# A change to a kernel

A Trainium2 kernel in Tile for eight cores. Each change is traced through the code before it is run; then its result is given, and at the end why.

## The inputs

From the reference program:

~~~python
D_MODEL = 1024
BATCH = 1
SEQ = 1024
DEPTH = 1
HEAD_DIM = 64
N_Q_HEADS = 8
N_KV_HEADS = 2
Q_PER_KV = N_Q_HEADS // N_KV_HEADS
ATTN_WIDTH = N_Q_HEADS * HEAD_DIM
KV_WIDTH = N_KV_HEADS * HEAD_DIM
ROPE_PAIRS = HEAD_DIM // 4
ROPE_THETA = 10000.0
Q_BLOCK = 128
POOL_WINDOWS = (2, 4, 8, 16)
N_POOL_GROUPS = len(POOL_WINDOWS)
POOL_WIDTH = D_MODEL - ATTN_WIDTH
POOL_GROUP_DIM = POOL_WIDTH // N_POOL_GROUPS
MIX_WIDTH = ATTN_WIDTH + POOL_WIDTH
IN_WIDTH = ATTN_WIDTH + 2 * KV_WIDTH + POOL_WIDTH
D_FF = ((8 * D_MODEL // 3 + 255) // 256) * 256
GRID_W = 64
EPS = 1e-6
kernel_name = "hybrid_gqa_axialrope_multiscale_pool_swiglu"
_drawn_inputs = setup_float32
def setup_float32(seed: int = 0) -> dict:
    key = jax.random.key(0)
    ks = jax.random.split(key, 14)
    f32 = jnp.float32
    def nrm(k, shape, fan_in):
        return jax.random.normal(k, shape, f32) * fan_in ** -0.5
    def gain(k, shape):
        return 1.0 + 0.05 * jax.random.normal(k, shape, f32)
    res_scale = (2 * DEPTH) ** -0.5
    return {
        "x": jax.random.normal(ks[0], (BATCH, SEQ, D_MODEL), f32),
        "norm1_g": gain(ks[1], (DEPTH, D_MODEL)),
        "w_in": nrm(ks[2], (DEPTH, D_MODEL, IN_WIDTH), D_MODEL),
        "q_norm_g": gain(ks[3], (DEPTH, HEAD_DIM)),
        "k_norm_g": gain(ks[4], (DEPTH, HEAD_DIM)),
        "pool_w": nrm(ks[5], (DEPTH, N_POOL_GROUPS, POOL_GROUP_DIM, POOL_GROUP_DIM), POOL_GROUP_DIM),
        "pool_b": 0.02 * jax.random.normal(ks[6], (DEPTH, N_POOL_GROUPS, POOL_GROUP_DIM), f32),
        "pool_scale": gain(ks[7], (DEPTH, POOL_WIDTH)),
        "w_out": nrm(ks[8], (DEPTH, MIX_WIDTH, D_MODEL), MIX_WIDTH) * res_scale,
        "norm2_g": gain(ks[9], (DEPTH, D_MODEL)),
        "w_gate": nrm(ks[10], (DEPTH, D_MODEL, D_FF), D_MODEL),
        "w_up": nrm(ks[11], (DEPTH, D_MODEL, D_FF), D_MODEL),
        "w_down": nrm(ks[12], (DEPTH, D_FF, D_MODEL), D_FF) * res_scale,
    }
def setup_float32(seed=0):
    import zlib
    import numpy as np
    out = dict(_drawn_inputs(seed))
    spreads = {}
    factors = {'q_norm_g': 8.0, 'k_norm_g': 8.0, 'pool_b': 5.816, 'pool_scale': 2.678, 'norm2_g': 3.146}
    for name, (base, spread) in spreads.items():
        noise = np.random.default_rng([zlib.crc32(name.encode()), seed]).standard_normal(out[name].shape)
        drawn = base * np.exp(spread * noise) if base else spread * noise
        out[name] = __import__('jax').numpy.asarray(drawn.astype(out[name].dtype))
    for name, factor in factors.items():
        out[name] = (out[name] * factor).astype(out[name].dtype)
    return out
def setup_inputs():
    return {k: jnp.asarray(v).astype(jnp.bfloat16) for k, v in setup_float32(0).items()}
~~~

## The kernel

This version passes the check below.

~~~python
import numpy as np
from concourse import bass, mybir
from concourse.masks import make_identity
from concourse.libnrt import PhysicalAddress, get_dma_mask_from_physical, logical_to_physical_core_id
BF = mybir.dt.bfloat16
F32 = mybir.dt.float32
ALU = mybir.AluOpType
ACTF = mybir.ActivationFunctionType
AX = mybir.AxisListType
EPS = 1e-6
D = 1024
FH = 1408
NF = 11
WINDOWS = (2, 4, 8, 16)
GROUPS = [list(range(8))]
def input_shard_spec():
    return {
        "x": (None, ("core_a", "core_b", "hbm"), None),
        "w_gate": (None, None, "hbm"),
        "w_up": (None, None, "hbm"),
    }
def _rope_tables():
    t = np.arange(1024)
    row = (t // 64).astype(np.float64)
    col = (t % 64).astype(np.float64)
    inv = 10000.0 ** (-np.arange(16) / 16.0)
    ar, ac = row[:, None] * inv, col[:, None] * inv
    cos = np.concatenate([np.cos(ar), np.cos(ar), np.cos(ac), np.cos(ac)], 1)
    sin = np.concatenate([-np.sin(ar), np.sin(ar), -np.sin(ac), np.sin(ac)], 1)
    return np.concatenate([cos, sin], 1).astype(np.float32)
def _pool_tables():
    S = 1024
    full = np.zeros((4, S, S), np.float64)
    for g, w in enumerate(WINDOWS):
        for t in range(S):
            lo, hi = max(t - w // 2, 0), min(t - w // 2 + w, S)
            full[g, lo:hi, t] += 1.0 / (hi - lo)
            full[g, t, t] -= 1.0
    main = np.zeros((8, 128, 4, 128))
    halo = np.zeros((8, 128, 4, 128))
    for r in range(8):
        o = slice(r * 128, r * 128 + 128)
        for g in range(4):
            main[r, :, g] = full[g, o, o]
            if r > 0:
                halo[r, (r - 1) * 16 + 8 : r * 16, g] = full[g, r * 128 - 8 : r * 128, o]
            if r < 7:
                halo[r, (r + 1) * 16 : (r + 1) * 16 + 8, g] = full[g, r * 128 + 128 : r * 128 + 136, o]
    return np.concatenate([main, halo], 2).reshape(8 * 128, 1024)
def kernel(tc, ins, outs):
    import ml_dtypes
    nc = tc.nc
    out = outs[0]
    x, w_in, w_out = ins["x"], ins["w_in"], ins["w_out"]
    w_gate, w_up, w_down = ins["w_gate"], ins["w_up"], ins["w_down"]
    rope_d = nc.inline_tensor(_rope_tables(), name="rope_table")
    pool_d = nc.inline_tensor(_pool_tables().astype(ml_dtypes.bfloat16), name="pool_table")
    with tc.sbuf_pool(name="const", bufs=1) as cp, tc.psum_pool(name="psx", bufs=1) as psx, tc.psum_pool(name="pss", bufs=2) as pss, tc.psum_pool(
        name="psm", bufs=4
    ) as psm:
        def tl(shape, dt, name):
            return cp.tile(shape, dt, name=name)
        POOL = [mybir.EngineType.Pool]
        def arms():
            for arm in tc.SwitchCoreId(POOL, n=256):
                rank = arm.logical % 8
                phys = [
                    logical_to_physical_core_id(arm.logical - rank + i, arm.node_id_4, trn_type="TRN2")
                    for i in range(8)
                ]
                assert phys[rank] == arm.pa.phys
                yield rank, phys
        def send(moves, sm=None):
            cc.remote_dma_fused(
                [
                    bass.RemoteDMATransfer(
                        dma_engine_mask=mask,
                        pieces=[
                            (
                                [src],
                                [
                                    bass.Dst(
                                        dst,
                                        rid=PhysicalAddress.from_phys(ph).rid,
                                        pnc=PhysicalAddress.from_phys(ph).pnc,
                                        write_sem=(sm or own[0]).sem,
                                    )
                                ],
                            )
                            for dst, src in pieces
                        ],
                    )
                    for ph, mask, pieces, *own in moves
                ]
            )
        def all_masks(rank, phys):
            taken, res = 0, {}
            order = sorted(range(8), key=lambda i: bin(get_dma_mask_from_physical(phys[rank], phys[i])).count("1"))
            for i in order:
                free = get_dma_mask_from_physical(phys[rank], phys[i]) & ~taken
                mine = [e for e in range(16) if free >> e & 1][:2]
                assert len(mine) == 2
                res[i] = sum(1 << e for e in mine)
                taken |= res[i]
            return res
        def to_all(pieces_of, sm, acquire):
            for rank, phys in arms():
                masks = all_masks(rank, phys)
                send([(phys[i], masks[i], pieces_of(rank)) for i in range(8)], sm)
            cc.wait_inc(sm, 16, acquire=acquire)
        def dies(rank, phys):
            near = [i for i in range(8) if get_dma_mask_from_physical(phys[rank], phys[i]) == 0xFFFF]
            far = [i for i in range(8) if i not in near]
            assert len(near) == 4 and rank in near
            return near, far
        def to_dies(pieces_of, sems, acquires):
            for rank, phys in arms():
                near, other = dies(rank, phys)
                slot = near.index(rank)
                moves, taken = [], 0
                for far, to in ((1, other), (0, near)):
                    for i in to:
                        free = get_dma_mask_from_physical(phys[rank], phys[i]) & ~taken
                        mine = [e for e in range(16) if free >> e & 1][:2]
                        assert len(mine) == 2
                        mask = sum(1 << e for e in mine)
                        taken |= mask
                        moves.append((phys[i], mask, pieces_of(far, slot), sems[far]))
                send(moves)
            for far in range(2):
                cc.wait_inc(sems[far], 8, acquire=acquires[far])
        def to_pair(dst, src, sm):
            for rank, phys in arms():
                m = get_dma_mask_from_physical(phys[rank], phys[rank ^ 1])
                assert m == 0xFFFF
                send([(phys[rank ^ 1], m, [(dst, src)])], sm)
            cc.wait_inc(sm, 16, acquire=[dst])
        def to_zero(dst_of, src, sm, acquire):
            for rank, phys in arms():
                if rank:
                    m = get_dma_mask_from_physical(phys[rank], phys[0])
                    send([(phys[0], m, [(dst_of(rank), src)])], sm)
                else:
                    n = sum(bin(get_dma_mask_from_physical(phys[i], phys[0])).count("1") for i in range(1, 8))
                    cc.wait_inc(sm, n, acquire=acquire)
        x_t = [tl([128, 512], BF, f"x_t{c}") for c in range(2)]
        wkv = tl([128, 8, 256], BF, "wkv")
        wq = [tl([128, 8, 256], BF, f"wq{g}") for g in range(2)]
        wu = [tl([128, 8, 256], BF, f"wu{g}") for g in range(2)]
        wo = tl([128, 8, D], BF, "wo")
        wg = tl([128, 8, FH], BF, "wg")
        wup = tl([128, 8, FH], BF, "wup")
        wd = tl([128, 2 * NF, D], BF, "wd")
        g_row = [tl([8, 128], BF, f"g_row{i}") for i in range(2)]
        qk_g = tl([128, 2, 64], BF, "qk_g")
        rope = tl([128, 2, 64], F32, "rope")
        ptab = tl([128, 2, 4, 128], BF, "ptab")
        pw = tl([128, 4, 128], BF, "pw")
        pbs_row = tl([8, 128], BF, "pbs_row")
        kT_all = [tl([128, 4, 2, 128], BF, f"kT_all{d}") for d in range(2)]
        v_all = [tl([128, 4, 130], BF, f"v_all{d}") for d in range(2)]
        halo = tl([128, 512], BF, "halo")
        h2T = [tl([128, n, 128], BF, f"h2T{i}") for i, n in enumerate((4, 2, 2))]
        h2P = tl([128, 8, 128], BF, "h2P")
        actT = tl([128, NF, 128], BF, "actT")
        actS = tl([128, NF, 128], BF, "actS")
        actP = tl([128, NF, 128], BF, "actP")
        rbc = tl([128, 128], F32, "rbc")
        rbcP = tl([128, 128], F32, "rbcP")
        gath = wq + wu
        def after(load, *others):
            for o in others:
                tc.add_manual_dep(
                    load.ins,
                    o.ins.name,
                    mybir.DependencyInfo(mybir.DependencyClass.Sync, mybir.DependencyReason.DATA),
                    reason="hold the load",
                )
            return load
        def late(i, o):
            tc.add_manual_dep(
                i.ins,
                o.ins.name,
                mybir.DependencyInfo(mybir.DependencyClass.NoSync, mybir.DependencyReason.DATA),
                reason="issue order",
            )
            return i
        w_in_v = w_in[0].rearrange("(k p) n -> p k n", p=128)
        for c in range(2):
            nc.sync.dma_start(out=x_t[c][:], in_=x[0, :, 512 * c : 512 * c + 512])
        nc.scalar.dma_start(out=g_row[0][:], in_=ins["norm1_g"][0, :].rearrange("(a b) -> a b", a=8))
        nc.scalar.preload_act_table_set("natural_log_exp_and_others")
        nc.sync.dma_start(out=wkv[:], in_=w_in_v[:, :, 512:768])
        pid_s = nc.sync.partition_id()
        nc.sync.dma_start(
            out=rope[:].rearrange("p a b -> p (a b)"), in_=rope_d[bass.ds(pid_s * 128, 128), :]
        )
        for g in range(2):
            nc.sync.dma_start(out=wq[g][:], in_=w_in_v[:, :, 256 * g : 256 * g + 256])
        nc.sync.dma_start(out=wu[0][:], in_=w_in_v[:, :, 768:1024])
        ident = tl([128, 128], BF, "ident")
        identf = tl([128, 128], F32, "identf")
        make_identity(nc, ident[:])
        nc.gpsimd.dma_start(out=qk_g[:, 1, :], in_=ins["k_norm_g"][0:1, :].broadcast_to([128, 64]))
        nc.gpsimd.dma_start(out=qk_g[:, 0, :], in_=ins["q_norm_g"][0:1, :].broadcast_to([128, 64]))
        nc.gpsimd.dma_start(out=g_row[1][:], in_=ins["norm2_g"][0, :].rearrange("(a b) -> a b", a=8))
        make_identity(nc, identf[:])
        warm_t = tl([128, 512], BF, "warm_t")
        eps_t = tl([128, 1], F32, "eps_t")
        qT = tl([128, 8, 128], BF, "qT")
        v_own = tl([128, 130], BF, "v_own")
        nc.vector.memset(warm_t[:].bitcast(F32), 0.0)
        nc.vector.memset(eps_t[:], EPS)
        ones2 = float(np.frombuffer(np.array([0x3F803F80], np.uint32).tobytes(), np.float32)[0])
        def fill(eng, ap, v):
            eng.memset(ap.bitcast(F32), v)
        for d in range(2):
            fill(nc.vector, kT_all[d][64:128, :, :, :].rearrange("p a b c -> p (a b c)"), ones2)
        fill(nc.vector, qT[64:128, :, :].rearrange("p a b -> p (a b)"), 0.0)
        nc.gpsimd.memset(v_own[:], 1.0)
        seq = tc.keep_in_program_order
        def mm(*a, **k):
            return seq(nc.tensor.matmul(*a, **k))
        def tr(*a):
            return seq(nc.tensor.transpose(*a))
        def warm(n):
            w = pss.tile([128, 512], F32, name="warm", tag="s1")
            for i in range(n):
                mm(w[:], warm_t[:, 0:128], warm_t[:], start=True, stop=True)
        warm(5)
        def rsqrt(dst, src, scale, bias, nm):
            ln = tl(list(src.shape), F32, nm)
            nc.scalar.activation(out=ln[:], in_=src, func=ACTF.Ln, scale=scale, bias=bias)
            return nc.scalar.activation(out=dst, in_=ln[:], func=ACTF.Exp, scale=-0.5)
        cc_cm = tc.collective(
            replica_groups=GROUPS,
            shared_outs=[t[0:64, :, :, :] for t in kT_all]
            + [t[:] for t in v_all]
            + [halo[:], h2P[:], rbcP[:]],
            sems=5,
        )
        cc = cc_cm.__enter__()
        sem = cc.sems
        gcol = [tl([128, 8], F32, f"gcol{i}") for i in range(2)]
        def put_gain(i):
            gps = psm.tile([128, 8], BF, name="gps", tag="mm")
            tr(gps[:], g_row[i][:], ident[0:8, 0:8])
            nc.vector.tensor_copy(gcol[i][:], gps[:])
        put_gain(0)
        def transposed(dst, src_of, gain):
            for j, (a, n) in enumerate(((0, 4), (4, 2), (6, 2))):
                tp = psm.tile([128, n, 128], BF, name="tp", tag="mm")
                for i in range(n):
                    tr(tp[:, i, :], src_of(a + i), ident[:])
                if j < 2:
                    last = nc.vector.tensor_mul(
                        dst[j][:], tp[:], gain[:, a : a + n].unsqueeze(2).broadcast_to([128, n, 128])
                    )
                else:
                    for i in range(n):
                        nc.scalar.activation(
                            out=dst[j][:, i, :], in_=tp[:, i, :], func=ACTF.Copy, scale=gain[:, a + i : a + i + 1]
                        )
            return last
        def block(t, k):
            return t[0][:, k, :] if k < 4 else t[(k - 2) // 2][:, k % 2, :]
        xT = [tl([128, n, 128], BF, f"xT{i}") for i, n in enumerate((4, 2, 2))]
        xt_ins = transposed(xT, lambda k: x_t[k // 4][:, k % 4 * 128 : k % 4 * 128 + 128], gcol[0])
        warm(2)
        junk = tl([128, D], BF, "junk")
        ss1 = tl([128, 2], F32, "ss1")
        for c in range(2):
            nc.scalar.activation(
                out=junk[:, 512 * c : 512 * c + 512], in_=x_t[c][:], func=ACTF.Square, accum_out=ss1[:, c : c + 1]
            )
        ms1 = tl([128, 1], F32, "ms1")
        late(nc.vector.tensor_add(ms1[:], ss1[:, 0:1], ss1[:, 1:2]), xt_ins)
        rstd1 = tl([128, 1], F32, "rstd1")
        rsqrt(rstd1[:], ms1[:], 1.0 / D, eps_t[:], "ln1")
        epsb = tl([128, 1], F32, "epsb")
        late(nc.vector.tensor_scalar(epsb[:], ms1[:], EPS / D, EPS * EPS, ALU.mult, ALU.add), xt_ins)
        tabA = tl([128, 2, 64], F32, "tabA")
        tabB = tl([128, 2, 64], F32, "tabB")
        for i in (1, 0):
            late(nc.vector.tensor_mul(tabA[:, i, :], rope[:, 0, :], qk_g[:, i, :]), xt_ins)
            for pr in range(2):
                ov = tabB[:, i, :].rearrange("p (h a b) -> p h a b", h=2, a=2)[:, :, pr, :]
                sv = rope[:, 1, :].rearrange("p (h a b) -> p h a b", h=2, a=2)[:, :, pr, :]
                gv = qk_g[:, i, :].rearrange("p (h a b) -> p h a b", h=2, a=2)[:, :, 1 - pr, :]
                late(nc.vector.tensor_mul(ov, sv, gv), xt_ins)
        def norm_rope(ps, nh, ti, dst, nm, act_after=None, dve_after=None, red_after=None):
            sq = tl([128, nh, 64], F32, nm + "sq")
            psv = ps.rearrange("p (h d) -> p h d", h=nh)
            i = nc.scalar.activation(out=sq[:], in_=psv, func=ACTF.Square)
            if act_after:
                late(i, act_after)
            t1 = tl([128, nh, 64], F32, nm + "t1")
            i = nc.vector.tensor_mul(t1[:], psv, tabA[:, ti : ti + 1, :].broadcast_to([128, nh, 64]))
            if dve_after:
                late(i, dve_after)
            ss = tl([128, nh], F32, nm + "ss")
            i = nc.vector.tensor_reduce(ss[:], sq[:], AX.X, ALU.add)
            if red_after:
                late(i, red_after)
            ex = rsqrt(ss[:], ss[:], 1.0 / 64, epsb[:], nm + "ln")
            t2 = tl([128, nh, 64], F32, nm + "t2")
            t2v = t2[:].rearrange("p h (f a b) -> p h f a b", f=2, a=2)
            pv = psv.rearrange("p h (f a b) -> p h f a b", f=2, a=2)
            tv = (
                tabB[:, ti : ti + 1, :]
                .broadcast_to([128, nh, 64])
                .rearrange("p h (f a b) -> p h f a b", f=2, a=2)
            )
            for pr in range(2):
                i = nc.vector.tensor_mul(t2v[:, :, :, pr, :], pv[:, :, :, 1 - pr, :], tv[:, :, :, pr, :])
                if red_after:
                    late(i, red_after)
            nc.vector.tensor_add(t1[:], t1[:], t2[:])
            return ex, nc.vector.tensor_mul(dst, t1[:], ss[:].unsqueeze(2).broadcast_to([128, nh, 64]))
        def proj_in(ps, w):
            for k in range(8):
                mm(ps, block(xT, k), w[:, k, :], start=(k == 0), stop=(k == 7), skip_group_check=True)
        kv_ps = psm.tile([128, 256], F32, name="kv_ps", tag="mm")
        proj_in(kv_ps[:], wkv)
        kT_own = tl([64, 2, 128], BF, "kT_own")
        k_rot = tl([128, 2, 64], BF, "k_rot")
        k_exp, k_last = norm_rope(kv_ps[:, 0:128], 2, 1, k_rot[:], "k")
        v_ins = nc.scalar.activation(
            out=v_own[:].rearrange("p (g d) -> p g d", g=2)[:, :, 0:64],
            in_=kv_ps[:, 128:256].rearrange("p (g d) -> p g d", g=2),
            func=ACTF.Copy,
            scale=rstd1[:],
        )
        late(v_ins, k_exp)
        q_ps = [psm.tile([128, 256], F32, name="q_ps", tag="mm") for g in range(2)]
        proj_in(q_ps[0][:], wq[0])
        warm(2)
        ktp = psm.tile([64, 2, 128], BF, name="ktp", tag="mm")
        for g in range(2):
            tr(ktp[:, g, :], k_rot[:, g, :], ident[:])
        hold = k_copy = nc.vector.tensor_copy(kT_own[:], ktp[:])
        to_dies(
            lambda far, sl: [(v_all[far][:, sl, :], v_own[:]), (kT_all[far][0:64, sl, :, :], kT_own[:])],
            (sem[3], sem[4]),
            [[v_all[d][:], kT_all[d][0:64, :, :, :]] for d in range(2)],
        )
        def ld(o, i, *g):
            return after(nc.sync.dma_start(out=o, in_=i), *g)
        ld(wu[1][:], w_in_v[:, :, 1024:1280], hold)
        ld(ptab[:].rearrange("p a g b -> p (a g b)"), pool_d[bass.ds(pid_s * 128, 128), :], hold)
        ld(pw[:], ins["pool_w"][0].rearrange("g c d -> c g d"), hold)
        ld(pbs_row[0:4, :], ins["pool_b"][0], hold)
        ld(pbs_row[4:8, :], ins["pool_scale"][0, :].rearrange("(a b) -> a b", a=4), hold)
        q_nat = tl([128, 8, 65], BF, "q_nat")
        u_own = tl([128, 512], BF, "u_own")
        def finish_q(g):
            norm_rope(q_ps[g][:], 4, 0, q_nat[:, 4 * g : 4 * g + 4, 0:64], f"q{g}", v_ins, k_last, k_copy)
            qtp = psm.tile([64, 4, 128], BF, name="qtp", tag="mm")
            for h in range(4):
                tr(qtp[:, h, :], q_nat[:, 4 * g + h, 0:64], ident[:])
            nc.scalar.activation(out=qT[0:64, 4 * g : 4 * g + 4, :], in_=qtp[:], func=ACTF.Copy)
        mx = tl([128, 8, 2], F32, "mx")
        xo = [psx.tile([128, 512], F32, name=f"xo{c}") for c in range(2)]
        mixT = [tl([128, 128], BF, f"mixT{k}") for k in range(8)]
        def score(hh, c):
            s1 = pss.tile([128, 512], F32, name="s1", tag="s1")
            mm(s1[:], qT[:, hh, :], kT_all[c][:, :, hh // 4, :], start=True, stop=True)
            seq(nc.vector.tensor_reduce(mx[:, hh, c : c + 1], s1[:], AX.X, ALU.max))
        def proj_x(c):
            mm(xo[c][:], ident[:], x_t[c][:], start=True, stop=False, skip_group_check=True)
        def proj_out(k, c):
            mm(
                xo[c][:],
                mixT[k][:],
                wo[:, k, 512 * c : 512 * c + 512],
                start=False,
                stop=(k == 3),
                skip_group_check=True,
            )
        proj_in(q_ps[1][:], wq[1])
        proj_x(0)
        proj_x(1)
        u_ps = psm.tile([128, 512], F32, name="u_ps", tag="mm")
        proj_in(u_ps[:, 0:256], wu[0])
        finish_q(0)
        warm(3)
        finish_q(1)
        score(0, 0)
        score(1, 0)
        proj_in(u_ps[:, 256:512], wu[1])
        hold = nc.scalar.activation(out=u_own[:], in_=u_ps[:], func=ACTF.Copy, scale=rstd1[:])
        to_all(
            lambda r: [(halo[16 * r : 16 * r + 8, :], u_own[0:8, :]), (halo[16 * r + 8 : 16 * r + 16, :], u_own[120:128, :])],
            sem[0],
            [halo[:]],
        )
        score(2, 0)
        score(3, 0)
        wo_v = w_out[0].rearrange("(k p) n -> p k n", p=128)
        wg_v = w_gate[0].rearrange("(k p) n -> p k n", p=128)
        wu_v = w_up[0].rearrange("(k p) n -> p k n", p=128)
        ld(wo[:, 4:8, :], wo_v[:, 4:8, :], hold)
        ld(wo[:, 0:4, :], wo_v[:, 0:4, :], hold)
        for a, b in ((0, 512), (512, 1024), (1024, 1408)):
            ld(wg[:, :, a:b], wg_v[:, :, a:b], hold)
            ld(wup[:, :, a:b], wu_v[:, :, a:b], hold)
        a_nat = tl([128, 8, 64], BF, "a_nat")
        def max_of(p):
            hs = slice(2 * p, 2 * p + 2)
            seq(nc.vector.tensor_reduce(q_nat[:, hs, 64:65], mx[:, hs, :].unsqueeze(2), AX.X, ALU.max, negate=True))
        def put_max(p):
            hs = slice(2 * p, 2 * p + 2)
            mps = psm.tile([65, 2, 128], BF, name="mps", tag="mm")
            for h in range(2):
                tr(mps[:, h, :], q_nat[:, 2 * p + h, :], ident[:])
            seq(nc.scalar.activation(out=qT[64:65, hs, :], in_=mps[64:65, :, :], func=ACTF.Copy))
        o_tiles = {}
        def probs(e):
            p, j = e // 4, e % 4
            s2 = psm.tile([128, 2, 2, 128], F32, name="s2", tag="mm")
            for i in range(2):
                kt = 2 * j + i
                mm(
                    s2[:, i, :, :],
                    kT_all[kt // 4][:, kt % 4, p // 2, :],
                    qT[:, 2 * p : 2 * p + 2, :],
                    start=True,
                    stop=True,
                )
            pT = cp.tile([128, 2, 2, 128], BF, name="pT", bufs=4)
            seq(nc.scalar.activation(out=pT[:], in_=s2[:], func=ACTF.Exp, scale=0.125))
            return pT
        def values(e, pT):
            p, j = e // 4, e % 4
            if j == 0:
                o_tiles[p] = psm.tile([128, 2, 65], F32, name="o_ps", tag="mm")
            o_ps = o_tiles[p]
            for i in range(2):
                kt = 2 * j + i
                for h in range(2):
                    mm(
                        o_ps[:, h, :],
                        pT[:, i, h, :],
                        v_all[kt // 4][:, kt % 4, 65 * (p // 2) : 65 * (p // 2) + 65],
                        start=(kt == 0 and h == 0),
                        stop=(kt == 7),
                        skip_group_check=True,
                    )
        def norm_out(p):
            o_ps = o_tiles[p]
            rs = tl([128, 2, 1], F32, f"rs{p}")
            seq(nc.vector.reciprocal(rs[:], o_ps[:, :, 64:65]))
            seq(
                nc.vector.tensor_mul(
                    a_nat[:, 2 * p : 2 * p + 2, :], o_ps[:, :, 0:64], rs[:].broadcast_to([128, 2, 64])
                )
            )
        def put_mix(p):
            atp = psm.tile([128, 128], BF, name="atp", tag="mm")
            tr(atp[:], a_nat[:, 2 * p : 2 * p + 2, :].rearrange("p h d -> p (h d)"), ident[:])
            seq(nc.vector.tensor_copy(mixT[p][:], atp[:]))
        pbs = tl([128, 8], F32, "pbs")
        bs = tl([128, 4], F32, "bs")
        pooledT = tl([128, 4, 128], BF, "pooledT")
        def pool_a():
            pps = psm.tile([128, 8], BF, name="pps", tag="mm")
            tr(pps[:], pbs_row[:], ident[0:8, 0:8])
            seq(nc.vector.tensor_copy(pbs[:], pps[:]))
            seq(nc.vector.tensor_mul(bs[:], pbs[:, 0:4], pbs[:, 4:8]))
            put_gain(1)
            p_ps = psm.tile([128, 4, 128], F32, name="p_ps", tag="mm")
            for g in range(4):
                mm(p_ps[:, g, :], u_own[:, 128 * g : 128 * g + 128], ptab[:, 0, g, :], start=True, stop=False)
                mm(p_ps[:, g, :], halo[:, 128 * g : 128 * g + 128], ptab[:, 1, g, :], start=False, stop=True)
            seq(nc.scalar.activation(out=pooledT[:], in_=p_ps[:], func=ACTF.Copy))
        def pool_b():
            y_ps = [psm.tile([128, 2, 128], F32, name="y_ps", tag="mm") for i in range(2)]
            for g in range(4):
                mm(y_ps[g // 2][:, g % 2, :], pw[:, g, :], pooledT[:, g, :], start=True, stop=True)
            for g in range(4):
                src = y_ps[g // 2][:, g % 2, :]
                if g < 2:
                    seq(
                        nc.scalar.activation(
                            out=mixT[4 + g][:],
                            in_=src,
                            func=ACTF.Identity,
                            scale=pbs[:, 4 + g : 5 + g],
                            bias=bs[:, g : g + 1],
                        )
                    )
                else:
                    seq(
                        nc.vector.tensor_scalar(
                            mixT[4 + g][:], src, pbs[:, g : g + 1], pbs[:, 4 + g : 5 + g], ALU.add, ALU.mult
                        )
                    )
        score(0, 1)
        score(1, 1)
        max_of(0)
        score(2, 1)
        put_max(0)
        after_probs = {
            0: lambda: (score(3, 1), max_of(1)),
            1: lambda: score(4, 0),
            2: lambda: (put_max(1), score(4, 1)),
            3: lambda: (score(5, 0), pool_a()),
            4: lambda: (score(5, 1), max_of(2), norm_out(0)),
            5: lambda: score(6, 0),
            6: lambda: (put_max(2), score(6, 1), put_mix(0)),
            7: lambda: score(7, 0),
            8: lambda: (score(7, 1), max_of(3), norm_out(1)),
            9: lambda: pool_b(),
            10: lambda: (put_max(3), put_mix(1), proj_out(0, 0)),
            11: lambda: proj_out(0, 1),
            12: lambda: (proj_out(4, 0), norm_out(2)),
            13: lambda: proj_out(4, 1),
            14: lambda: (put_mix(2), proj_out(5, 0)),
            15: lambda: proj_out(5, 1),
        }
        prev = None
        for e in range(16):
            pT = probs(e)
            if prev is not None:
                values(e - 1, prev)
            prev = pT
            after_probs[e]()
        values(15, prev)
        norm_out(3)
        for k, c in ((6, 0), (6, 1), (7, 0), (7, 1)):
            proj_out(k, c)
        put_mix(3)
        for k, c in ((1, 0), (1, 1), (2, 0), (2, 1)):
            proj_out(k, c)
        proj_out(3, 0)
        proj_out(3, 1)
        warm(2)
        x1b = [tl([128, 256], BF, f"x1b{i}") for i in range(4)]
        for i in range(4):
            src = xo[i // 2][:, 256 * (i % 2) : 256 * (i % 2) + 256]
            if i < 2:
                seq(nc.vector.tensor_copy(x1b[i][:], src))
            else:
                seq(nc.scalar.activation(out=x1b[i][:], in_=src, func=ACTF.Copy))
        transposed(h2T, lambda k: x1b[k // 2][:, k % 2 * 128 : k % 2 * 128 + 128], gcol[1])
        for rank, phys in arms():
            m = get_dma_mask_from_physical(phys[rank], phys[rank ^ 1])
            send([(phys[rank ^ 1], m, [(h2P[:, a : a + n, :], h2T[i][:]) for i, a, n in ((0, 0, 4), (1, 4, 2), (2, 6, 2))])], sem[1])
        cc.wait_inc(sem[1], 16, acquire=[h2P[:]])
        ss2 = tl([128, 2], F32, "ss2")
        for c in range(2):
            s = slice(512 * c, 512 * c + 512)
            tc.keep_in_program_order(
                nc.scalar.activation(out=junk[:, s], in_=xo[c][:], func=ACTF.Square, accum_out=ss2[:, c : c + 1])
            )
        rstd2 = tl([128, 1], F32, "rstd2")
        nc.vector.tensor_add(rstd2[:], ss2[:, 0:1], ss2[:, 1:2])
        rsqrt(rstd2[:], rstd2[:], 1.0 / D, eps_t[:], "ln2")
        def spread_rstd():
            rb = psm.tile([128, 128], F32, name="rb", tag="mm")
            mm(rb[:], rstd2[:].broadcast_to([128, 128]), identf[:], start=True, stop=True)
            hold = nc.vector.tensor_copy(rbc[:], rb[:])
            to_pair(rbcP[:], rbc[:], sem[2])
            cc_cm.__exit__(None, None, None)
            return hold
        gus = {}
        def gate_up(f, side):
            fs = slice(128 * f, 128 * f + 128)
            if side == 0:
                gus[f] = psm.tile([128, 2, 256], F32, name="gu", tag="mm")
            for wi, w in ((0, wg), (1, wup)):
                for k in range(8):
                    mm(
                        gus[f][:, wi, 128 * side : 128 * side + 128],
                        w[:, k, fs],
                        h2P[:, k, :] if side else block(h2T, k),
                        start=(k == 0),
                        stop=(k == 7),
                        skip_group_check=True,
                    )
            if side == 0:
                return
            gu = gus[f]
            sc = cp.tile([128, 2, 2, 128], F32, name="sc", bufs=3)
            for i, r in ((1, rbcP), (0, rbc)):
                nc.vector.tensor_mul(
                    sc[:, :, i, :],
                    gu[:, :, 128 * i : 128 * i + 128],
                    r[:].unsqueeze(1).broadcast_to([128, 2, 128]),
                )
            sg = cp.tile([128, 2, 128], F32, name="sg", bufs=3)
            nc.scalar.activation(out=sg[:], in_=sc[:, 0, :, :], func=ACTF.Silu)
            nc.vector.tensor_mul(actS[:, f, :], sg[:, 1, :], sc[:, 1, 1, :])
            nc.vector.tensor_mul(actT[:, f, :], sg[:, 0, :], sc[:, 1, 0, :])
            if f in (3, 7, 10):
                a = {3: 0, 7: 4, 10: 8}[f]
                i = {3: 4, 7: 5, 10: 6}[f]
                to_pair(actP[:, a : f + 1, :], actS[:, a : f + 1, :], sem[i])
        gate_up(0, 0)
        gate_up(1, 0)
        hold = spread_rstd()
        cc_cm = tc.collective(replica_groups=GROUPS, shared_outs=[actP[:]] + [t[:] for t in gath], sems=7)
        cc = cc_cm.__enter__()
        sem = cc.sems
        gate_up(2, 0)
        gate_up(0, 1)
        par = nc.sync.snap(pid_s % 2)
        own_off = nc.sync.snap(par * FH)
        oth_off = nc.sync.snap(FH - par * FH)
        wd_own = w_down[0, bass.ds(own_off, FH), :].rearrange("(f p) n -> p f n", p=128)
        wd_oth = w_down[0, bass.ds(oth_off, FH), :].rearrange("(f p) n -> p f n", p=128)
        for c in range(2):
            s = slice(512 * c, 512 * c + 512)
            ld(wd[:, 0:NF, s], wd_own[:, :, s], hold)
        for c in range(2):
            s = slice(512 * c, 512 * c + 512)
            ld(wd[:, NF : 2 * NF, s], wd_oth[:, :, s], hold)
        for f in range(3, NF):
            gate_up(f - 2, 1)
            gate_up(f, 0)
        gate_up(NF - 2, 1)
        gate_up(NF - 1, 1)
        o_sb = tl([128, 4, 256], BF, "o_sb")
        out_v = out[0].rearrange("(r p) (c n) -> p r c n", p=128, c=4)
        def down(c, half, fs=range(NF)):
            s = slice(256 * c, 256 * c + 256)
            for f in fs:
                tc.keep_in_program_order(
                    nc.tensor.matmul(
                        xo[c // 2][:, 256 * (c % 2) : 256 * (c % 2) + 256],
                        (actT, actP)[half][:, f, :],
                        wd[:, half * NF + f, s],
                        start=False,
                        stop=(half == 1 and f == NF - 1),
                        skip_group_check=True,
                    )
                )
            if half == 0:
                return
            nc.vector.tensor_copy(o_sb[:, c, :], xo[c // 2][:, 256 * (c % 2) : 256 * (c % 2) + 256])
            to_zero(lambda r: gath[c][:, r, :], o_sb[:, c, :], sem[c], [gath[c][:]])
            nc.sync.dma_start(out=out_v[:, 0, c, :], in_=o_sb[:, c, :])
            nc.sync.dma_start(out=out_v[:, 1:8, c, :], in_=gath[c][:, 1:8, :])
        down(0, 0, range(NF - 1))
        down(1, 0, range(NF - 1))
        down(0, 0, (NF - 1,))
        down(1, 0, (NF - 1,))
        for c, half in ((0, 1), (2, 0), (2, 1), (1, 1), (3, 0), (3, 1)):
            down(c, half)
        cc_cm.__exit__(None, None, None)
~~~

## The check

Each version is built for the chip and then run in the instruction-level simulator with its race detector on. The run must end, and the outputs must be finite and agree with the reference within bounds. A version can fail by a data race, a semaphore race, a deadlock, NaN or inf, wrong values, a read of memory that it has not written, or a refusal by the build. The simulator fills memory that was never written with NaN and refuses most reads of bytes that still belong to an earlier tile. Tile gives a tile its slot at its first write; tiles of one tag take their slots in the order in which the code first writes them, while other ready work may be reordered; a deadlock over slots is found when the kernel is built. The race detector takes semaphore waits and drains, with what follows from them, as order. Queue order serves between TensorE's matmuls and transposes, except in the row-tile case below; on another engine it does not order a compute instruction's write after an earlier compute instruction's read, whatever the distance. It also counts as data races, when nothing orders them, two engines on one PSUM bank and 32-partition quadrant, reads included; two matmuls from different row tiles of one tiling mode into one bank and quadrant; and two Pool instructions in which different Q7 cores both read or both write the same 16 partitions, the cores being counted from each operand's start partition. A wait on an engine's compute instruction covers its earlier compute instructions. Most reads of SBUF or PSUM bytes last written under another tensor's name are refused, padding included.

## Change 1, to the kernel above

~~~diff
--- before.py
+++ after.py
@@ -55,9 +55,7 @@
     w_gate, w_up, w_down = ins["w_gate"], ins["w_up"], ins["w_down"]
     rope_d = nc.inline_tensor(_rope_tables(), name="rope_table")
     pool_d = nc.inline_tensor(_pool_tables().astype(ml_dtypes.bfloat16), name="pool_table")
-    with tc.sbuf_pool(name="const", bufs=1) as cp, tc.psum_pool(name="psx", bufs=1) as psx, tc.psum_pool(name="pss", bufs=2) as pss, tc.psum_pool(
-        name="psm", bufs=4
-    ) as psm:
+    with tc.sbuf_pool(name="const", bufs=1) as cp, tc.psum_pool(name="psm", bufs=8) as psm:
         def tl(shape, dt, name):
             return cp.tile(shape, dt, name=name)
         POOL = [mybir.EngineType.Pool]
@@ -188,7 +186,6 @@
         w_in_v = w_in[0].rearrange("(k p) n -> p k n", p=128)
         for c in range(2):
             nc.sync.dma_start(out=x_t[c][:], in_=x[0, :, 512 * c : 512 * c + 512])
-        nc.scalar.dma_start(out=g_row[0][:], in_=ins["norm1_g"][0, :].rearrange("(a b) -> a b", a=8))
         nc.scalar.preload_act_table_set("natural_log_exp_and_others")
         nc.sync.dma_start(out=wkv[:], in_=w_in_v[:, :, 512:768])
         pid_s = nc.sync.partition_id()
@@ -197,9 +194,9 @@
         )
         for g in range(2):
             nc.sync.dma_start(out=wq[g][:], in_=w_in_v[:, :, 256 * g : 256 * g + 256])
-        nc.sync.dma_start(out=wu[0][:], in_=w_in_v[:, :, 768:1024])
         ident = tl([128, 128], BF, "ident")
         identf = tl([128, 128], F32, "identf")
+        nc.gpsimd.dma_start(out=g_row[0][:], in_=ins["norm1_g"][0, :].rearrange("(a b) -> a b", a=8))
         make_identity(nc, ident[:])
         nc.gpsimd.dma_start(out=qk_g[:, 1, :], in_=ins["k_norm_g"][0:1, :].broadcast_to([128, 64]))
         nc.gpsimd.dma_start(out=qk_g[:, 0, :], in_=ins["q_norm_g"][0:1, :].broadcast_to([128, 64]))
@@ -224,10 +221,10 @@
         def tr(*a):
             return seq(nc.tensor.transpose(*a))
         def warm(n):
-            w = pss.tile([128, 512], F32, name="warm", tag="s1")
+            w = psm.tile([128, 512], F32, name="warm", tag="mm")
             for i in range(n):
                 mm(w[:], warm_t[:, 0:128], warm_t[:], start=True, stop=True)
-        warm(5)
+        warm(4)
         def rsqrt(dst, src, scale, bias, nm):
             ln = tl(list(src.shape), F32, nm)
             nc.scalar.activation(out=ln[:], in_=src, func=ACTF.Ln, scale=scale, bias=bias)
@@ -258,20 +255,23 @@
                     )
                 else:
                     for i in range(n):
-                        nc.scalar.activation(
+                        c_ins = nc.scalar.activation(
                             out=dst[j][:, i, :], in_=tp[:, i, :], func=ACTF.Copy, scale=gain[:, a + i : a + i + 1]
                         )
-            return last
+            return last, c_ins
         def block(t, k):
             return t[0][:, k, :] if k < 4 else t[(k - 2) // 2][:, k % 2, :]
         xT = [tl([128, n, 128], BF, f"xT{i}") for i, n in enumerate((4, 2, 2))]
-        xt_ins = transposed(xT, lambda k: x_t[k // 4][:, k % 4 * 128 : k % 4 * 128 + 128], gcol[0])
+        xt_ins, xt_act = transposed(xT, lambda k: x_t[k // 4][:, k % 4 * 128 : k % 4 * 128 + 128], gcol[0])
         warm(2)
         junk = tl([128, D], BF, "junk")
         ss1 = tl([128, 2], F32, "ss1")
         for c in range(2):
-            nc.scalar.activation(
-                out=junk[:, 512 * c : 512 * c + 512], in_=x_t[c][:], func=ACTF.Square, accum_out=ss1[:, c : c + 1]
+            late(
+                nc.scalar.activation(
+                    out=junk[:, 512 * c : 512 * c + 512], in_=x_t[c][:], func=ACTF.Square, accum_out=ss1[:, c : c + 1]
+                ),
+                xt_act,
             )
         ms1 = tl([128, 1], F32, "ms1")
         late(nc.vector.tensor_add(ms1[:], ss1[:, 0:1], ss1[:, 1:2]), xt_ins)
@@ -320,14 +320,16 @@
         def proj_in(ps, w):
             for k in range(8):
                 mm(ps, block(xT, k), w[:, k, :], start=(k == 0), stop=(k == 7), skip_group_check=True)
-        kv_ps = psm.tile([128, 256], F32, name="kv_ps", tag="mm")
-        proj_in(kv_ps[:], wkv)
+        k_ps = psm.tile([128, 128], F32, name="k_ps", tag="mm")
+        proj_in(k_ps[:], wkv[:, :, 0:128])
+        v_ps = psm.tile([128, 128], F32, name="v_ps", tag="mm")
+        proj_in(v_ps[:], wkv[:, :, 128:256])
         kT_own = tl([64, 2, 128], BF, "kT_own")
         k_rot = tl([128, 2, 64], BF, "k_rot")
-        k_exp, k_last = norm_rope(kv_ps[:, 0:128], 2, 1, k_rot[:], "k")
+        k_exp, k_last = norm_rope(k_ps[:], 2, 1, k_rot[:], "k")
         v_ins = nc.scalar.activation(
             out=v_own[:].rearrange("p (g d) -> p g d", g=2)[:, :, 0:64],
-            in_=kv_ps[:, 128:256].rearrange("p (g d) -> p g d", g=2),
+            in_=v_ps[:].rearrange("p (g d) -> p g d", g=2),
             func=ACTF.Copy,
             scale=rstd1[:],
         )
@@ -346,11 +348,14 @@
         )
         def ld(o, i, *g):
             return after(nc.sync.dma_start(out=o, in_=i), *g)
+        ld(wu[0][:], w_in_v[:, :, 768:1024], hold)
         ld(wu[1][:], w_in_v[:, :, 1024:1280], hold)
         ld(ptab[:].rearrange("p a g b -> p (a g b)"), pool_d[bass.ds(pid_s * 128, 128), :], hold)
         ld(pw[:], ins["pool_w"][0].rearrange("g c d -> c g d"), hold)
         ld(pbs_row[0:4, :], ins["pool_b"][0], hold)
         ld(pbs_row[4:8, :], ins["pool_scale"][0, :].rearrange("(a b) -> a b", a=4), hold)
+        wo_v = w_out[0].rearrange("(k p) n -> p k n", p=128)
+        ld(wo[:, 4:8, :], wo_v[:, 4:8, :], hold)
         q_nat = tl([128, 8, 65], BF, "q_nat")
         u_own = tl([128, 512], BF, "u_own")
         def finish_q(g):
@@ -360,13 +365,14 @@
                 tr(qtp[:, h, :], q_nat[:, 4 * g + h, 0:64], ident[:])
             nc.scalar.activation(out=qT[0:64, 4 * g : 4 * g + 4, :], in_=qtp[:], func=ACTF.Copy)
         mx = tl([128, 8, 2], F32, "mx")
-        xo = [psx.tile([128, 512], F32, name=f"xo{c}") for c in range(2)]
+        xo = []
         mixT = [tl([128, 128], BF, f"mixT{k}") for k in range(8)]
         def score(hh, c):
-            s1 = pss.tile([128, 512], F32, name="s1", tag="s1")
+            s1 = psm.tile([128, 512], F32, name="s1", tag="mm")
             mm(s1[:], qT[:, hh, :], kT_all[c][:, :, hh // 4, :], start=True, stop=True)
             seq(nc.vector.tensor_reduce(mx[:, hh, c : c + 1], s1[:], AX.X, ALU.max))
         def proj_x(c):
+            xo.append(psm.tile([128, 512], F32, name=f"xo{c}", tag="mm"))
             mm(xo[c][:], ident[:], x_t[c][:], start=True, stop=False, skip_group_check=True)
         def proj_out(k, c):
             mm(
@@ -378,13 +384,13 @@
                 skip_group_check=True,
             )
         proj_in(q_ps[1][:], wq[1])
-        proj_x(0)
-        proj_x(1)
+        put_gain(1)
+        finish_q(0)
+        warm(2)
         u_ps = psm.tile([128, 512], F32, name="u_ps", tag="mm")
         proj_in(u_ps[:, 0:256], wu[0])
-        finish_q(0)
-        warm(3)
         finish_q(1)
+        warm(2)
         score(0, 0)
         score(1, 0)
         proj_in(u_ps[:, 256:512], wu[1])
@@ -396,12 +402,10 @@
         )
         score(2, 0)
         score(3, 0)
-        wo_v = w_out[0].rearrange("(k p) n -> p k n", p=128)
         wg_v = w_gate[0].rearrange("(k p) n -> p k n", p=128)
         wu_v = w_up[0].rearrange("(k p) n -> p k n", p=128)
-        ld(wo[:, 4:8, :], wo_v[:, 4:8, :], hold)
         ld(wo[:, 0:4, :], wo_v[:, 0:4, :], hold)
-        for a, b in ((0, 512), (512, 1024), (1024, 1408)):
+        for a, b in ((0, 512), (512, 1024)):
             ld(wg[:, :, a:b], wg_v[:, :, a:b], hold)
             ld(wup[:, :, a:b], wu_v[:, :, a:b], hold)
         a_nat = tl([128, 8, 64], BF, "a_nat")
@@ -460,58 +464,48 @@
             tr(atp[:], a_nat[:, 2 * p : 2 * p + 2, :].rearrange("p h d -> p (h d)"), ident[:])
             seq(nc.vector.tensor_copy(mixT[p][:], atp[:]))
         pbs = tl([128, 8], F32, "pbs")
-        bs = tl([128, 4], F32, "bs")
         pooledT = tl([128, 4, 128], BF, "pooledT")
-        def pool_a():
+        def put_pbs():
             pps = psm.tile([128, 8], BF, name="pps", tag="mm")
             tr(pps[:], pbs_row[:], ident[0:8, 0:8])
             seq(nc.vector.tensor_copy(pbs[:], pps[:]))
-            seq(nc.vector.tensor_mul(bs[:], pbs[:, 0:4], pbs[:, 4:8]))
-            put_gain(1)
+        def pool_a():
             p_ps = psm.tile([128, 4, 128], F32, name="p_ps", tag="mm")
             for g in range(4):
                 mm(p_ps[:, g, :], u_own[:, 128 * g : 128 * g + 128], ptab[:, 0, g, :], start=True, stop=False)
                 mm(p_ps[:, g, :], halo[:, 128 * g : 128 * g + 128], ptab[:, 1, g, :], start=False, stop=True)
             seq(nc.scalar.activation(out=pooledT[:], in_=p_ps[:], func=ACTF.Copy))
         def pool_b():
-            y_ps = [psm.tile([128, 2, 128], F32, name="y_ps", tag="mm") for i in range(2)]
+            y_ps = psm.tile([128, 4, 128], F32, name="y_ps", tag="mm")
             for g in range(4):
-                mm(y_ps[g // 2][:, g % 2, :], pw[:, g, :], pooledT[:, g, :], start=True, stop=True)
+                mm(y_ps[:, g, :], pw[:, g, :], pooledT[:, g, :], start=True, stop=True)
             for g in range(4):
-                src = y_ps[g // 2][:, g % 2, :]
-                if g < 2:
-                    seq(
-                        nc.scalar.activation(
-                            out=mixT[4 + g][:],
-                            in_=src,
-                            func=ACTF.Identity,
-                            scale=pbs[:, 4 + g : 5 + g],
-                            bias=bs[:, g : g + 1],
-                        )
+                seq(
+                    nc.vector.tensor_scalar(
+                        mixT[4 + g][:], y_ps[:, g, :], pbs[:, g : g + 1], pbs[:, 4 + g : 5 + g], ALU.add, ALU.mult
                     )
-                else:
-                    seq(
-                        nc.vector.tensor_scalar(
-                            mixT[4 + g][:], src, pbs[:, g : g + 1], pbs[:, 4 + g : 5 + g], ALU.add, ALU.mult
-                        )
-                    )
+                )
         score(0, 1)
         score(1, 1)
         max_of(0)
         score(2, 1)
+        put_pbs()
+        warm(1)
         put_max(0)
+        score(3, 1)
+        max_of(1)
         after_probs = {
-            0: lambda: (score(3, 1), max_of(1)),
-            1: lambda: score(4, 0),
-            2: lambda: (put_max(1), score(4, 1)),
-            3: lambda: (score(5, 0), pool_a()),
-            4: lambda: (score(5, 1), max_of(2), norm_out(0)),
-            5: lambda: score(6, 0),
-            6: lambda: (put_max(2), score(6, 1), put_mix(0)),
-            7: lambda: score(7, 0),
-            8: lambda: (score(7, 1), max_of(3), norm_out(1)),
-            9: lambda: pool_b(),
-            10: lambda: (put_max(3), put_mix(1), proj_out(0, 0)),
+            0: lambda: score(4, 0),
+            1: lambda: (put_max(1), score(4, 1)),
+            2: lambda: score(5, 0),
+            3: lambda: (score(5, 1), max_of(2), pool_a()),
+            4: lambda: (score(6, 0), norm_out(0)),
+            5: lambda: (put_max(2), score(6, 1)),
+            6: lambda: (score(7, 0), put_mix(0)),
+            7: lambda: (score(7, 1), max_of(3), pool_b()),
+            8: lambda: (proj_x(0), norm_out(1)),
+            9: lambda: (put_max(3), proj_x(1)),
+            10: lambda: (put_mix(1), proj_out(0, 0)),
             11: lambda: proj_out(0, 1),
             12: lambda: (proj_out(4, 0), norm_out(2)),
             13: lambda: proj_out(4, 1),
@@ -563,47 +557,36 @@
             to_pair(rbcP[:], rbc[:], sem[2])
             cc_cm.__exit__(None, None, None)
             return hold
-        gus = {}
         def gate_up(f, side):
             fs = slice(128 * f, 128 * f + 128)
-            if side == 0:
-                gus[f] = psm.tile([128, 2, 256], F32, name="gu", tag="mm")
+            gu = psm.tile([128, 2, 128], F32, name="gu", tag="mm")
             for wi, w in ((0, wg), (1, wup)):
                 for k in range(8):
                     mm(
-                        gus[f][:, wi, 128 * side : 128 * side + 128],
+                        gu[:, wi, :],
                         w[:, k, fs],
                         h2P[:, k, :] if side else block(h2T, k),
                         start=(k == 0),
                         stop=(k == 7),
                         skip_group_check=True,
                     )
-            if side == 0:
-                return
-            gu = gus[f]
-            sc = cp.tile([128, 2, 2, 128], F32, name="sc", bufs=3)
-            for i, r in ((1, rbcP), (0, rbc)):
-                nc.vector.tensor_mul(
-                    sc[:, :, i, :],
-                    gu[:, :, 128 * i : 128 * i + 128],
-                    r[:].unsqueeze(1).broadcast_to([128, 2, 128]),
-                )
-            sg = cp.tile([128, 2, 128], F32, name="sg", bufs=3)
-            nc.scalar.activation(out=sg[:], in_=sc[:, 0, :, :], func=ACTF.Silu)
-            nc.vector.tensor_mul(actS[:, f, :], sg[:, 1, :], sc[:, 1, 1, :])
-            nc.vector.tensor_mul(actT[:, f, :], sg[:, 0, :], sc[:, 1, 0, :])
-            if f in (3, 7, 10):
+            sc = cp.tile([128, 2, 128], F32, name="sc", bufs=4)
+            nc.vector.tensor_mul(sc[:], gu[:], (rbc, rbcP)[side][:].unsqueeze(1).broadcast_to([128, 2, 128]))
+            sg = cp.tile([128, 128], F32, name="sg", bufs=4)
+            nc.scalar.activation(out=sg[:], in_=sc[:, 0, :], func=ACTF.Silu)
+            nc.vector.tensor_mul((actT, actS)[side][:, f, :], sg[:], sc[:, 1, :])
+            if side and f in (3, 7, 10):
                 a = {3: 0, 7: 4, 10: 8}[f]
                 i = {3: 4, 7: 5, 10: 6}[f]
                 to_pair(actP[:, a : f + 1, :], actS[:, a : f + 1, :], sem[i])
         gate_up(0, 0)
         gate_up(1, 0)
         hold = spread_rstd()
-        cc_cm = tc.collective(replica_groups=GROUPS, shared_outs=[actP[:]] + [t[:] for t in gath], sems=7)
+        cc_cm = tc.collective(replica_groups=GROUPS, shared_outs=[actP[:]] + [t[:] for t in gath], sems=8)
         cc = cc_cm.__enter__()
         sem = cc.sems
-        gate_up(2, 0)
-        gate_up(0, 1)
+        ld(wg[:, :, 1024:1408], wg_v[:, :, 1024:1408], hold)
+        ld(wup[:, :, 1024:1408], wu_v[:, :, 1024:1408], hold)
         par = nc.sync.snap(pid_s % 2)
         own_off = nc.sync.snap(par * FH)
         oth_off = nc.sync.snap(FH - par * FH)
@@ -612,39 +595,43 @@
         for c in range(2):
             s = slice(512 * c, 512 * c + 512)
             ld(wd[:, 0:NF, s], wd_own[:, :, s], hold)
-        for c in range(2):
-            s = slice(512 * c, 512 * c + 512)
             ld(wd[:, NF : 2 * NF, s], wd_oth[:, :, s], hold)
-        for f in range(3, NF):
-            gate_up(f - 2, 1)
-            gate_up(f, 0)
-        gate_up(NF - 2, 1)
-        gate_up(NF - 1, 1)
-        o_sb = tl([128, 4, 256], BF, "o_sb")
-        out_v = out[0].rearrange("(r p) (c n) -> p r c n", p=128, c=4)
+        gate_up(2, 0)
+        for f in range(NF):
+            gate_up(f, 1)
+            if 3 <= f + 1 < NF - 2:
+                gate_up(f + 1, 0)
+        gate_up(NF - 2, 0)
+        gate_up(NF - 1, 0)
+        o_sb = tl([128, D], BF, "o_sb")
+        out_v = out[0].rearrange("(r p) n -> p r n", p=128)
+        chunks = ((0, 256), (512, 256), (256, 256), (768, 128), (896, 128))
+        gpos = (gath[0][:], gath[1][:], gath[2][:], gath[3][:, :, 0:128], gath[3][:, :, 128:256])
         def down(c, half, fs=range(NF)):
-            s = slice(256 * c, 256 * c + 256)
+            a, n = chunks[c]
             for f in fs:
-                tc.keep_in_program_order(
-                    nc.tensor.matmul(
-                        xo[c // 2][:, 256 * (c % 2) : 256 * (c % 2) + 256],
-                        (actT, actP)[half][:, f, :],
-                        wd[:, half * NF + f, s],
-                        start=False,
-                        stop=(half == 1 and f == NF - 1),
-                        skip_group_check=True,
-                    )
+                mm(
+                    xo[a // 512][:, a % 512 : a % 512 + n],
+                    (actT, actP)[half][:, f, :],
+                    wd[:, half * NF + f, a : a + n],
+                    start=False,
+                    stop=(half == 1 and f == NF - 1),
+                    skip_group_check=True,
                 )
             if half == 0:
                 return
-            nc.vector.tensor_copy(o_sb[:, c, :], xo[c // 2][:, 256 * (c % 2) : 256 * (c % 2) + 256])
-            to_zero(lambda r: gath[c][:, r, :], o_sb[:, c, :], sem[c], [gath[c][:]])
-            nc.sync.dma_start(out=out_v[:, 0, c, :], in_=o_sb[:, c, :])
-            nc.sync.dma_start(out=out_v[:, 1:8, c, :], in_=gath[c][:, 1:8, :])
-        down(0, 0, range(NF - 1))
-        down(1, 0, range(NF - 1))
-        down(0, 0, (NF - 1,))
-        down(1, 0, (NF - 1,))
-        for c, half in ((0, 1), (2, 0), (2, 1), (1, 1), (3, 0), (3, 1)):
-            down(c, half)
+            s = slice(a, a + n)
+            nc.vector.tensor_copy(o_sb[:, s], xo[a // 512][:, a % 512 : a % 512 + n])
+            to_zero(lambda r: gpos[c][:, r, :], o_sb[:, s], sem[(0, 1, 2, 3, 7)[c]], [gpos[c]])
+            nc.sync.dma_start(out=out_v[:, 0, s], in_=o_sb[:, s])
+            nc.sync.dma_start(out=out_v[:, 1:8, s], in_=gpos[c][:, 1:8, :])
+        down(0, 0, range(NF - 2))
+        down(1, 0, range(NF - 2))
+        down(0, 0, (NF - 2, NF - 1))
+        down(0, 1)
+        down(1, 0, (NF - 2, NF - 1))
+        down(1, 1)
+        for c in (2, 3, 4):
+            down(c, 0)
+            down(c, 1)
         cc_cm.__exit__(None, None, None)
~~~

### Trace

1. The diff in order.
- Pools: `psx` (two `xo` banks), `pss` (2) and `psm` (4) become one `psm` of 8 bufs, tag "mm"; 8 banks before and after.
- `g_row[0]` loads from gpsimd; the `wu[0]` load moves behind `hold`; `warm` uses tag "mm".
- `transposed` returns two instructions, and the Squares get `late(..., xt_act)`.
- `kv_ps` splits into `k_ps` and `v_ps`, each [128,128] F32.
- `wu[0]` and `wo[:, 4:8]` load after the K copy; `xo` is made inside `proj_x`, now called at e=8 and e=9; `put_gain(1)` moves up; `bs` goes.
- `pool_b` uses one `y_ps` and the Vector engine only; `put_pbs` is new; the schedule of scores shifts.
- `gate_up` handles one side per call with its own `gu`, `sc`, `sg`; the second collective has 8 sems.
- The last third of `wg` and `wup` loads after `spread_rstd`; the `wd` loads interleave; the output is cut into five chunks.

2. PSUM slots. Could eight shared slots jam? Early on, the live tiles are `k_ps`, `v_ps`, `q_ps[0]`, then `ktp`, `q_ps[1]`, `gps`, `qtp`, `u_ps`. `k_ps` is released by the rope multiplies, which the transposes into `ktp` need anyway, and `v_ps` by the Copy into `v_own`. `q_ps[0]` ends in `finish_q(0)` before `u_ps` is written. No eight stay held at once.

3. Attention slots. At e=4, `values(3)` precedes `norm_out(0)`, and at e=5 `values(4)` opens the next `o_ps`, so one accumulator is live. With it are one or two `s2`, an `s1`, an `mps` or `atp`, the `p_ps` of e=3 or the `y_ps` of e=7, and from e=8 the two long-lived `xo`. At e=9: `xo` 2, `o_ps` 1, `s2` 2, `mps` 1, which is six. It fits.

4. `xo` creation. Is `xo[c]` used before its append? `proj_x(0)` is in e=8 and `proj_x(1)` in e=9; the first `proj_out(0, 0)` is in e=10 and `proj_out(0, 1)` in e=11. Each `proj_x` runs with `start=True` over the full 512 columns, so every column is set before the adds. The remaining groups use `start=False`, which accumulates as the Trainium skill's PSUM page describes.

5. Pool branch. `put_pbs` writes `pbs` before e=0, ahead of `pool_b` at e=7. `pool_a` at e=3 writes `pooledT` first. The Vector form (y + b)·s equals the old Identity form s·y + b·s, so `bs` has no reader left. `y_ps` is 4·128·4 = 2048 bytes, one bank; the four `start=True` matmuls write separate columns and none accumulates on an earlier one, so clearing bits loses nothing.

6. Gains and projections. `put_gain(1)` reads `g_row[1]`, loaded by gpsimd early. `wkv[:, :, 0:128]` and `[128:256]` are K and V as before. `wu[0]` is loaded after `hold` but written in the code before `proj_in(u_ps[:, 0:256], wu[0])`, so the dependency is tracked.

7. `gate_up`. The old code returned at `if side == 0: return` before any read of `rbc`. The new code has no such return: after the 32 matmuls of either side comes `nc.vector.tensor_mul(sc[:], gu[:], (rbc, rbcP)[side][:]...)`. Side 0 selects `rbc`. Who writes `rbc` first?

8. The only write of `rbc` is `hold = nc.vector.tensor_copy(rbc[:], rb[:])` inside `spread_rstd`. The call order, unchanged, is `gate_up(0, 0)`, `gate_up(1, 0)`, `hold = spread_rstd()`. So the multiplies for f=0 and f=1 on side 0 are recorded before the tile has any writer. `rbc` comes from `tl([128, 128], F32, "rbc")`, with no memset and no earlier DMA; it is not among the shared outs either (`rbcP` is).

9. Could the scheduler move the multiply behind the copy? Dependencies follow the order in which the code records accesses. A read recorded before a write gives a write-after-read edge: the copy into `rbc` must follow the two multiplies. No later write feeds them. `seq` and `late` add no edge the other way. On every schedule the two multiplies therefore read a tile nobody has written, one that has not even received its slot, since the slot is given at first write. Had such bytes been read, they would be NaN fill and `actT[:, 0, :]` and `actT[:, 1, :]` would carry it to the output.

10. Side 1. `rbcP` is read first in `gate_up(0, 1)`, after `to_pair(rbcP[:], rbc[:], sem[2])` with its acquire of `rbcP`. That side is in order.

11. Loop coverage. `gate_up(2, 0)` comes first; f=0 and f=1 add no side 0; f=2 adds 3; f=7 adds 8; f=8 adds none; then 9 and 10 follow. Each block runs once per side. Columns 1024:1408 serve f=8 to 10, and those loads stand before the calls. `actS` pieces go at f=3, 7, 10 with all blocks of the range written.

12. Output chunks. Widths 256+256+256+128+128 = 1024. Sems used are 0,1,2,3,7 for chunks and 4,5,6 for `actP`, eight in all, none shared. `gpos[3]` and `gpos[4]` are disjoint halves of `gath[3]`. `down(0, 0, range(NF - 2))` reads `actT` 0 to 8, all written earlier. The evacuation of columns 0:256 in `xo[0]` and later matmuls into 256:512 share a bank, and Tile serialises same-bank pairs of two engines within a tensor. That closes it.

13. SBUF. `sc` goes from 3·2048 to 4·1024 bytes and `sg` from 3·1024 to 4·512, so use shrinks.

14. Weighing. The slots, semaphores and accumulation groups hold. The certain fault is the read of `rbc` in `gate_up(0, 0)`, recorded before its only write in `spread_rstd`. It does not depend on timing. The forecast is a refusal for reading memory that was never written; NaN in the output is the next candidate if the read were let through.

Verdict before the run: it reads memory that it has not written, or goes out of bounds (chance of passing: 3 in 100).

### Result

The version read memory that it had not written, or went out of bounds.

~~~text
concourse.bass_interp.WorkerFailure: Worker process crashed during simulation: 1 (exit code 1), 2 (exit code 1), 3 (exit code 1), 4 (exit code 1), 5 (exit code 1), 6 (exit code 1), 7 (exit code 1), 8 (exit code 1)
Worker 1 raised RuntimeError: Attempt to read data for sbuf tensor rbc_130 (id: 36) accessed memory that's uninitialized
(The other workers' errors are in this exception's `raised`, and on stderr.)
~~~

## Trying a fix

Steps 7 to 9 already found this fault. The `rbc` in `rbc_130` of worker 1's line is the tile that side 0 of `gate_up` multiplies by. The calls for f=0 and f=1 precede `spread_rstd`, its only writer, so that call must come first.

~~~diff
--- before.py
+++ after.py
@@ -580,7 +580,7 @@
                 i = {3: 4, 7: 5, 10: 6}[f]
                 to_pair(actP[:, a : f + 1, :], actS[:, a : f + 1, :], sem[i])
+        hold = spread_rstd()
         gate_up(0, 0)
         gate_up(1, 0)
-        hold = spread_rstd()
         cc_cm = tc.collective(replica_groups=GROUPS, shared_outs=[actP[:]] + [t[:] for t in gath], sems=8)
         cc = cc_cm.__enter__()
~~~

The copy into `rbc` is now recorded before both multiplies, so each waits for it. The matmul into `rb` needs only `rstd2` and `identf`, both written earlier, so no cycle arises. Beside the two `xo` banks, six slots serve `rb` and each `gu`, which its own multiply releases. Side 1, the late weight loads and the eight semaphores stay as traced. What remains is a fault that the early stop hid in the five output chunks; none shows on a recount. Chance of passing: 89 in 100.

The patched version passed the check.

The run confirms that the order of calls cures the fault; the patched version was not run on a chip. It adds more order than needed. "so that call must come first" is too strong: only the two multiplies had to follow the copy. The patch gives up running the 32 matmuls of blocks 0 and 1 ahead of the one into `rb`. Holding both `gu` tiles and scaling after `spread_rstd` would keep that overlap.

## Why change 1 failed

The rule comes from the code and the message: a tile that a multiply like these reads must be written before that read is recorded, since Tile orders a write recorded later after that read.

The same call order stands in the passing kernel. There the early return protected it: the first multiplies by the two factors were in `gate_up(0, 1)`, after `spread_rstd()`; the one earlier read of `rbc`, the send inside `spread_rstd`, also follows the copy.

A chip would be harmed too (not run): by the code, `actT[:, 0, :]` and `actT[:, 1, :]` would be computed with whatever bytes lay in `rbc` instead of the reciprocal norms.

The trace in hindsight. The forecast was right. Steps 7 to 9 decided it: the lost return, the single writer in `spread_rstd`, and dependencies that follow recorded order.

Step 7 is false in a count: "after the 32 matmuls of either side". One call runs 2 weights times 8 blocks, 16 matmuls. Step 3 is off by one where it has both `xo` live from e=8: `proj_x(1)` first writes the second at e=9, as step 4 says; its count at e=9 stands.

Step 9's words "has not even received its slot" rest on the slot being given at first write: the message shows only that the simulator found the tile uninitialized.

The failing version got through the build, where a deadlock over slots is found, so it bears out steps 2 and 3 on that point and the fit in SBUF. Its run stopped before any output was compared, so it does not settle steps 4 to 6 and 10 to 12. The patched version keeps those pools, chunks and semaphores and met no fault in the check.

To carry over. When a change merges two code paths and drops an early return, list what the formerly skipped lines read, and check at each existing call site that the tile's writer is recorded earlier.
